# A change to a kernel

A Trainium2 kernel in Tile. Each change is traced through the code before it is run; then its result is given, and at the end why.

## The inputs

From the reference program:

~~~python
D_MODEL = 1024
BATCH = 1
SEQ = 512
DEPTH = 1
MEM_LEN = 256
MIX_WIDTH = D_MODEL
HGRN_WIDTH = MIX_WIDTH // 2
MLSTM_WIDTH = MIX_WIDTH - HGRN_WIDTH
HGRN_HEADS = 4
HGRN_HEAD_DIM = HGRN_WIDTH // HGRN_HEADS
MLSTM_HEADS = 4
MLSTM_HEAD_DIM = MLSTM_WIDTH // MLSTM_HEADS
CONV_WIDTH = 5
XATTN_HEADS = 4
XATTN_HEAD_DIM = D_MODEL // XATTN_HEADS
D_FF = 4 * D_MODEL
CHUNK = 64
NORM_EPS = 1e-6
MLSTM_FGATE_BIAS = 3.0
IN_SPLITS = (HGRN_WIDTH, HGRN_WIDTH, HGRN_WIDTH, HGRN_WIDTH, HGRN_WIDTH,
             MLSTM_WIDTH, MLSTM_WIDTH, MLSTM_WIDTH, MLSTM_WIDTH,
             MLSTM_HEADS, MLSTM_HEADS, MLSTM_HEADS, MLSTM_HEADS)
D_IN = 5 * HGRN_WIDTH + 4 * MLSTM_WIDTH + 4 * MLSTM_HEADS
kernel_name = "bidir_hgrn2_mlstm_hybrid_encoder"
_drawn_inputs = setup_inputs
def setup_inputs(seed: int = 0) -> dict:
    key = jax.random.key(seed)
    ks = jax.random.split(key, 20)
    def nrm(k, shape, scale):
        return jax.random.normal(k, shape, jnp.float32) * scale
    def gain(k, shape):
        return 1.0 + 0.05 * jax.random.normal(k, shape, jnp.float32)
    fgate_offset = jnp.concatenate([jnp.zeros((D_IN - 2 * MLSTM_HEADS,), jnp.float32),
                                    jnp.full((2 * MLSTM_HEADS,), MLSTM_FGATE_BIAS, jnp.float32)])
    return {
        "x": nrm(ks[0], (BATCH, SEQ, D_MODEL), 1.0),
        "mem": nrm(ks[1], (BATCH, MEM_LEN, D_MODEL), 1.0),
        "norm_mix": gain(ks[2], (DEPTH, D_MODEL)),
        "norm_xattn": gain(ks[3], (DEPTH, D_MODEL)),
        "norm_mem": gain(ks[4], (DEPTH, D_MODEL)),
        "norm_mlp": gain(ks[5], (DEPTH, D_MODEL)),
        "norm_final": gain(ks[6], (D_MODEL,)),
        "w_in": nrm(ks[7], (DEPTH, D_MODEL, D_IN), D_MODEL ** -0.5),
        "b_in": nrm(ks[8], (DEPTH, D_IN), 0.02) + fgate_offset,
        "hgrn_lb_logits": nrm(ks[9], (2, DEPTH, HGRN_WIDTH), 0.5),
        "hgrn_norm": gain(ks[10], (DEPTH, HGRN_WIDTH)),
        "mlstm_conv_w": nrm(ks[11], (DEPTH, CONV_WIDTH, 2 * MLSTM_WIDTH), CONV_WIDTH ** -0.5),
        "mlstm_conv_b": nrm(ks[12], (DEPTH, 2 * MLSTM_WIDTH), 0.02),
        "mlstm_norm": gain(ks[13], (DEPTH, MLSTM_WIDTH)),
        "w_out": nrm(ks[14], (DEPTH, MIX_WIDTH, D_MODEL), MIX_WIDTH ** -0.5),
        "w_xq": nrm(ks[15], (DEPTH, D_MODEL, D_MODEL), D_MODEL ** -0.5),
        "w_xkv": nrm(ks[16], (DEPTH, D_MODEL, 2 * D_MODEL), D_MODEL ** -0.5),
        "w_xo": nrm(ks[17], (DEPTH, D_MODEL, D_MODEL), D_MODEL ** -0.5),
        "w_up": nrm(ks[18], (DEPTH, D_MODEL, D_FF), D_MODEL ** -0.5),
        "w_down": nrm(ks[19], (DEPTH, D_FF, D_MODEL), D_FF ** -0.5),
    }
def setup_inputs(seed=0):
    import zlib
    import numpy as np
    out = dict(_drawn_inputs(seed))
    spreads = {}
    factors = {'norm_xattn': 8.0,
     'norm_mem': 8.0,
     'hgrn_norm': 2.713,
     'mlstm_conv_b': 8.0,
     'mlstm_norm': 3.136,
     'norm_mlp': 6.197}
    for name, (base, spread) in spreads.items():
        noise = np.random.default_rng([zlib.crc32(name.encode()), seed]).standard_normal(out[name].shape)
        drawn = base * np.exp(spread * noise) if base else spread * noise
        out[name] = __import__('jax').numpy.asarray(drawn.astype(out[name].dtype))
    for name, factor in factors.items():
        out[name] = (out[name] * factor).astype(out[name].dtype)
    return out
~~~

## The kernel

This version passes the check below. Parts that the changes do not touch are left out, as marked.

~~~python
from contextlib import ExitStack
from itertools import chain
import numpy as np
import concourse.bass as bass
import concourse.tile as tile
from concourse import mybir
from concourse._compat import with_exitstack
F32 = mybir.dt.float32
F32R = mybir.dt.float32r
U8 = mybir.dt.uint8
AF = mybir.ActivationFunctionType
ALU = mybir.AluOpType
AX = mybir.AxisListType
PSUM = bass.MemoryType.PSUM
P = 128
S = 512
D = 1024
M = 256
KT = D // P
# ... lines 20 to 34 left out
LEVELS = (1, 2, 4, 8, 16, 32, 64)
def _split_order():
# ... lines 37 to 40 left out
    seq = t("in", 0, 1536) + [("d", "gate", 0, 0)]
    for g in (0, 512, 1024, 2048):
        seq += d("in", g, 2)
    for g in (0, 512, 1024):
        seq += d("in", g + 256, 2)
    seq += d("in", 2304, 2) + d("in", 2560, 2) + d("in", 3072, 2)
    seq += t("in", 0, 3584) + d("in", 4096, 2) + d("in", 4352, 2)
    seq += d("in", 2816, 2) + d("in", 3328, 2)
    seq += d("kv", 0, 8) + t("kv", 0, 1024) + t("kv", 0, 1536)
    seq += t("out", 0, 0) + t("out", 0, 512)
    seq += d("xq", 0, 8)
    seq += t("xo", 0, 0) + t("xo", 4, 512, 2)
    for f in range(4):
        for g in range(2):
            seq += d("up", 1024 * f + 256 * g, 2) + d("up", 1024 * f + 512 + 256 * g, 2)
        seq += [("t", "down", 8 * f + 2 * g + k, 0) for g in range(2) for k in (0, 4)]
        seq += [("t", "down", 8 * f + 2 * g + 4, 512) for g in range(2)]
    seq += [("t", "down", 8 * f + 2 * g, 512) for f in range(4) for g in range(2)]
    seq += t("xo", 0, 512, 2)
    return seq
SEQ = _split_order()
SIDX = {key: i for i, key in enumerate(SEQ)}
NSTREAM = SIDX["d", "up", 0, 0]
@with_exitstack
def trunk(ctx: ExitStack, tc: tile.TileContext, x, mem, wpk, vec, cst, lmask, rmask, rows, out):
# ... lines 66 to 71 stand in the diff
    cnt = [0]
    def nm(s):
        cnt[0] += 1
        return f"{s}_{cnt[0]}"
    def T(tag, w, bufs, dt=F32):
        return (sb if w == 516 else big).tile([P, w], dt, tag=tag, name=nm(tag), bufs=bufs)
    def mmb():
        return psm.tile([P, 512], F32, tag="mm", name=nm("mm"))
    def smb():
        return pss.tile([P, 512], F32, tag="sm", name=nm("sm"))
    def tiny(w):
        return sb.tile([P, w], F32, tag=f"tiny{w}", name=nm("tiny"), bufs=2 if w == 8 else 6)
    def ap(t, off, *dims):
        a = t[:, :]
        return bass.AP(a.tensor, a.offset + off, [list(a.ap[0])] + [list(d) for d in dims])
    A16 = lambda: T("as", 2624, 2)
    A4 = lambda dt=F32: T("a4", 1024, 10, dt)
    T2 = lambda: T("t2", 516, 5)
    G4 = lambda dt=F32: T("gate", 1024, 2, dt)
    RG = lambda: T("rg", 1024, 1)
    VV = lambda: T("vv", 516, 8)
    XT = lambda: [T("xT", 4096, 2, F32R) for _ in range(2)]
    YT1 = lambda dt=F32R: T("yT", 1024, 8, dt)
# ... lines 95 to 102 stand in the diff
    xfull = [xin[t // 2][:, (t % 2) * 1280:(t % 2) * 1280 + 1025] for t in range(4)]
    xtile = [z[:, 0:1024] for z in xfull]
    misc = sb.tile([P, 64], F32, name="misc")
    nh = misc[:, 0:1]
    nh0 = misc[:, 1:2]
    ones = T2()
    gp.memset(ones[:, 0:P], 1.0)
    gp.memset(nh0, -0.5)
    for t in range(4):
        gp.memset(xfull[t][:, 1024:1025], float(np.sqrt(EPS * D)))
    nh_made = sc.activation(nh, nh0, AF.Copy)
    def behind(a, b):
        tc.add_manual_dep(a.ins, b.ins.name, mybir.DependencyInfo(mybir.DependencyClass.NoSync, mybir.DependencyReason.DATA),
                          reason="order of an engine")
# ... lines 117 to 120 left out
    behind(nc.scalar.dma_start(out=cs, in_=cst[:, 0:NC1]), row_load)
# ... lines 122 to 125 left out
    def keep_busy(n):
        for _ in range(n):
# ... lines 128 to 130 left out
    with tc.manual_schedule(engines={mybir.EngineType.PE}):
        keep_busy(6)
        spread(0)
        keep_busy(4)
    def small_setup():
# ... lines 136 to 145 stand in the diff
        sc.activation(le, le, AF.Exp)
        v.reciprocal(lr, le)
        v.tensor_tensor(out=le, in0=le, in1=lr, op=ALU.mult)
        v.tensor_tensor(out=lb[:, 0:8], in0=le, in1=le, op=ALU.subtract)
        v.tensor_scalar(out=lb[:, 8:16], in0=lb[:, 0:8], scalar1=-1.0, scalar2=1.0, op0=ALU.mult, op1=ALU.add)
# ... lines 151 to 153 left out
    selr = sb.tile([P, 8], F32R, name="selr")
    lb = misc[:, 10:26]
    negb = misc[:, 2:10]
    def rstd_of(ss, w, n):
# ... lines 158 to 160 left out
        gp.tensor_tensor(out=r, in0=ms, in1=nh.to_broadcast([P, w]), op=ALU.pow)
# ... lines 162 to 165 left out
    def tick():
        for _ in range(rate[0]):
            tick1()
    def tick1():
        if chains:
            turn[0] += 1
            g = chains[turn[0] % min(2, len(chains))]
            try:
                next(g)
# ... lines 175 to 183 left out
    def load(i):
        if i >= NSTREAM or i in st_tiles:
            return
        t = T("st", 1024, 3)
        nc.sync.dma_start(out=t, in_=wpk[i])
        st_tiles[i] = t
    def split(i):
# ... lines 191 to 194 left out
        hi, lo = T("wh", 1024, 3, F32R), T("wl", 1024, 3, F32R)
        made = split_out(hi, lo, s)
        hl_tiles[i] = (hi, lo)
        return made[1]
    def weights(key):
        i = SIDX[key]
        with (tc.high_priority() if i > 2 else ExitStack()):
# ... lines 202 to 208 stand in the diff
        pe.matmul(ps, lhsT=ah, rhs=bh, start=first, stop=False)
        pe.matmul(ps, lhsT=ah, rhs=bl, start=False, stop=False)
        pe.matmul(ps, lhsT=al, rhs=bh, start=False, stop=last)
    def xk(tiles, n=512):
        o = []
        for k in range(8):
            t = tiles[k // 4]
            b = (k % 4) * 2 * n
            o.append((t[:, b:b + n], t[:, b + n:b + 2 * n]))
        return o
    def proj_d(mat, c0, xs, n=512, count=2):
        for j in range(count):
# ... lines 221 to 227 left out
            yield ps
            tick()
    def proj_t(mat, k0, c0, xs, ntile=4, pre=None, late=False):
        acc = [mmb() for _ in range(ntile)]
        def part(t, q, w):
            for k in range(2):
                kk = 2 * q + k
                xh, xl = xs[kk][0][:, t * P:t * P + P], xs[kk][1][:, t * P:t * P + P]
                z = slice(k * 512, k * 512 + 512)
                mm3(acc[t], xh, xl, w[0][:, z], w[1][:, z], kk == 0, kk == 7)
        for q in range(2 if late else 3):
            w = weights(("t", mat, k0 + 2 * q, c0))
            for t in range(ntile):
                part(t, q, w)
                if t % 2 == 1:
                    tick()
        if pre is not None:
            pre()
        tail = [(q, weights(("t", mat, k0 + 2 * q, c0))) for q in range(2 if late else 3, 4)]
        for t in range(ntile):
            for q, w in tail:
                part(t, q, w)
            yield t, acc[t]
# ... lines 251 to 263 left out
    def x_stat(t):
        ss = tiny(1)
        if t == 0:
            s0, s1 = tiny(1), tiny(1)
            sc.activation(junk[:, 512:1025], xfull[t][:, 512:1025], AF.Square, scale=1.0 / 32, accum_out=s1)
            xg = xfull[t][:, 0:512]
            v.scalar_tensor_tensor(out=junk0[:, 0:512], in0=xg, scalar=1.0 / D, in1=xg, op0=ALU.mult, op1=ALU.mult, accum_out=s0)
            v.tensor_tensor(out=ss, in0=s0, in1=s1, op=ALU.add)
# ... lines 272 to 274 left out
        gp.tensor_tensor(out=rx[t], in0=ss, in1=nh, op=ALU.pow)
# ... lines 276 to 282 left out
    def x_split(t, g):
        p3 = tp[t, g][:, :].rearrange("p (k t) -> p k t", t=P)
        split_out(ap(xT[g], t * P, [1024, 4], [1, P]), ap(xT[g], 512 + t * P, [1024, 4], [1, P]), p3)
    acc_v = [mmb() for _ in range(4)]
# ... lines 287 to 341 left out
    def bias_row(i):
        b = T2()
        nc.sync.dma_start(out=b[:, 0:512], in_=rows[1 + i // 2:2 + i // 2, (i % 2) * 512:(i % 2) * 512 + 512].to_broadcast([P, 512]))
# ... lines 345 to 348 left out
    for t, ps in enumerate(acc_v):
# ... lines 350 to 352 left out
        vh.append(d)
    ys = [None] * 8
    def hgrn_evac(p, which, psums, st):
        for j, ps in psums:
            h = 2 * p + j
            if which == 0:
                sg = T2()
                bq = vc[:, V_Q + h:V_Q + h + 1]
                sc.activation(sg[:, 0:512], ps, AF.Sigmoid, bias=bq)
                qt = T2()
                v.scalar_tensor_tensor(out=qt[:, 0:512], in0=ps, scalar=bq, in1=sg[:, 0:512], op0=ALU.add, op1=ALU.mult)
                st[h] = {"q": qt}
            else:
                dr = which - 1
                s_ = st[h]
# ... lines 368 to 375 left out
                oml, lbc = lb[:, 8 + c:9 + c], lb[:, c:c + 1]
                v.tensor_scalar(out=sg, in0=sg, scalar1=oml, scalar2=lbc, op0=ALU.mult, op1=ALU.add)
                v.tensor_scalar(out=kk, in0=kk, scalar1=oml, scalar2=None, op0=ALU.mult)
    def hgrn_pair(p):
# ... lines 380 to 402 stand in the diff
                                tc.add_manual_dep(mm.ins, o.ins.name,
                                                  mybir.DependencyInfo(mybir.DependencyClass.NoSync, mybir.DependencyReason.DATA),
                                                  reason="both heads together")
        def kcomb(j, L):
            return sc.activation(kc[j].rearrange("p (b e j) -> p b e j", e=2, j=L),
# ... lines 408 to 439 stand in the diff
                for c in range(3):
# ... lines 441 to 448 stand in the diff
                ps = smb()
                for c in range(3):
                    z = slice(c * P, c * P + P)
                    pe.matmul(ps[:, z], lhsT=kT[j][dr][:, z], rhs=vh[dr + c][:, h * P:h * P + P], start=True, stop=True)
                c = 2 * dr
                sc.activation(St[j][dr][:, c * P:c * P + P], ps[:, c * P:c * P + P], AF.Copy)
                for n in range(2):
                    o, c = c, c + (-1 if dr else 1)
                    z = dr * 640 + c * P
                    v.scalar_tensor_tensor(out=St[j][dr][:, c * P:c * P + P], in0=St[j][dr][:, o * P:o * P + P], scalar=f[j][:, z:z + 1],
                                           in1=ps[:, c * P:c * P + P], op0=ALU.mult, op1=ALU.add)
            yield
        outs = []
        for j, h in enumerate(hs):
            ps = smb()
            for t in range(4):
                z = slice(t * P, t * P + P)
                terms = [(A[j][:, z], vh[t][:, h * P:h * P + P])]
                if t > 0:
                    terms.append((q2[j][:, 512 + t * P:640 + t * P], St[j][0][:, t * P - P:t * P]))
                if t < 3:
                    terms.append((q2[j][:, z], St[j][1][:, z]))
                for n, (a, b) in enumerate(terms):
                    pe.matmul(ps[:, z], lhsT=a, rhs=b, start=n == 0, stop=n == len(terms) - 1)
            o = T2()
            sc.activation(o[:, 0:512], ps, AF.Copy)
            outs.append(head_out(o, hst[h]["gate"], V_HN + h, h))
            next(outs[j])
            if j == 1:
                scored.add(p)
            yield
        for g in outs:
            yield from g
    def update(q2, k, f, L):
        nb = 512 // (2 * L)
        qa = ap(q2, 0, [512 + L, 2], [2 * L, nb], [1, L])
        ta = ap(f, 512 + L, [-(512 + L), 2], [2 * L, nb], [0, L])
        op = v.tensor_tensor(out=qa, in0=qa, in1=ta, op=ALU.mult)
        ka = ap(k, 0, [512 + L, 2], [2 * L, nb], [1, L])
        tb = ap(f, L, [512 - L, 2], [2 * L, nb], [0, L])
        v.tensor_tensor(out=ka, in0=ka, in1=tb, op=ALU.mult)
        fa = ap(f, 0, [512, 2], [2 * L, nb])
        fb = ap(f, L, [512, 2], [2 * L, nb])
        v.tensor_tensor(out=fa, in0=fa, in1=fb, op=ALU.mult)
        return [op]
    def head_out(o, gate, gcol, idx):
        junk = T2()
# ... lines 496 to 499 left out
        r, _ = rstd_of(ss, 4, P)
        v.tensor_tensor(out=o[:, 0:512].rearrange("p (t e) -> p t e", e=P),
                        in0=o[:, 0:512].rearrange("p (t e) -> p t e", e=P),
                        in1=r.unsqueeze(2).to_broadcast([P, 4, P]), op=ALU.mult)
        yield
        ps = smb()
# ... lines 506 to 510 left out
        split_out(ys[idx][0], ys[idx][1], gate)
        yield
# ... lines 513 to 516 left out
        ps = mmb()
# ... lines 518 to 524 left out
    def gates_chain():
        grow = ml["grow"]
        ps = smb()
        for t in range(4):
            pe.transpose(ps[:, t * P:t * P + P], grow[:, t * P:t * P + P], ident)
        gt = sb.tile([P, 64], F32, name="gt")
# ... lines 531 to 550 left out
        for _ in range(4):
            yield
# ... lines 553 to 555 left out
        for i, c in enumerate((C_INC, C_SUF, C_ISUF, C_PRE, C_ONE)):
            pe.matmul(pb[:, i * 32:i * 32 + 32], lhsT=tri[:, c:c + P], rhs=lf, start=True, stop=True)
        bd = sb.tile([P, 128], F32, name="bd")
# ... lines 559 to 562 left out
        for dr in range(2):
            v.tensor_tensor(out=bg(0, dr), in0=igd(dr), in1=pg(2 * dr, dr), op=ALU.subtract)
            v.tensor_tensor(out=bg(1, dr), in0=igd(dr), in1=pg(2 * dr + 1, dr), op=ALU.add)
        for dr in range(2):
# ... lines 567 to 569 left out
        yield
        lp = A4()
        gp.memset(lp[:, 0:512], 0.0)
        for dr in range(2):
            v.tensor_copy(ap(lp, dr * 32, [P, 4], [1, 4]), ap(lf, dr * 4, [8, 4], [1, 4]))
            v.tensor_copy(ap(lp, 64 + dr * 32, [P, 4], [1, 4]), igd(dr))
        ps = smb()
# ... lines 577 to 579 left out
        sc.activation(lrow[0:64, 0:512], ps[0:64, :], AF.Copy)
        sc.activation(grow[0:64, 0:512], ps[64:128, :], AF.Copy)
        rm = lp[:, 512:1024]
        nc.sync.dma_start(out=rm[0:64, 0:512], in_=rmask)
        yield
        fm = A4()
        Fr, mr = fm[:, 0:512], fm[:, 512:1024]
        gp.memset(Fr[0:64, 0:512], 0.0)
        gp.memset(mr[0:64, 0:512], 0.0)
        def rows_ap(t, dr):
# ... lines 590 to 592 left out
            return bass.AP(a.tensor, a.offset + 511, [list(a.ap[0]), [-1, 512]])
        for dr in range(2):
            v.tensor_tensor_scan(out=rows_ap(mr, dr), data0=rows_ap(lrow, dr), data1=rows_ap(grow, dr),
                                 initial=0.0, op0=ALU.add, op1=ALU.max)
        yield
        for dr in range(2):
            v.tensor_tensor_scan(out=rows_ap(Fr, dr), data0=rows_ap(rm, dr), data1=rows_ap(lrow, dr),
                                 initial=0.0, op0=ALU.mult, op1=ALU.add)
        yield
        ps = smb()
        for t in range(4):
            pe.transpose(ps[:, t * 64:t * 64 + 64], mr[0:64, t * P:t * P + P], ident[0:64, 0:64])
        em = sb.tile([P, 32], F32, name="em")
        sc.activation(em[:, :].rearrange("p (w g h) -> p w g h", g=2, h=4), ap(ps, 0, [64, 4], [32, 2], [1, 4]), AF.Exp, scale=-1.0)
        ml["em"] = em
        mc = sb.tile([P, 32], F32, name="mc")
        sc.activation(mc[:, :].rearrange("p (w g h) -> p w g h", g=2, h=4), ap(ps, 0, [64, 4], [32, 2], [1, 4]), AF.Copy)
        pm = smb()
        for dr in range(2):
# ... lines 612 to 616 left out
        for dr in range(2):
# ... lines 618 to 634 left out
        for t, ps in proj_t("in", 0, 3584, xs):
# ... lines 636 to 659 left out
    def mlstm_chain(h, gate):
        q, k = mq[h][:, 0:512], mq[h][:, 512:1024]
        St = A16()
# ... lines 663 to 665 left out
        kw = lambda dr: St[:, 1032 + dr * 388:1032 + dr * 388 + 384]
        cst_ = lambda c, dr: St[:, 1032 + dr * 388 + c * 129:1032 + dr * 388 + c * 129 + 129]
        for dr in range(2):
# ... lines 669 to 686 left out
        ps = smb()
# ... lines 688 to 690 left out
        for dr in range(2):
# ... lines 692 to 694 left out
        for dr in range(2):
# ... lines 696 to 698 left out
        for dr in range(2):
# ... lines 700 to 702 left out
        for dr in range(2):
# ... lines 704 to 744 left out
        for j, ps in enumerate(proj_d("in", c0, xs)):
# ... lines 746 to 782 left out
    for t in range(2):
# ... lines 784 to 791 left out
        r, _ = rstd_of(ss, 1, D)
# ... lines 793 to 798 left out
    for k in range(8):
        ps = smb()
# ... lines 801 to 803 left out
        hi, lo = ms[k]
# ... lines 805 to 808 left out
    kT = [A4(F32R) for _ in range(4)]
    for i in range(4):
        for j, ps in enumerate(proj_d("kv", 256 * i, ms, 256)):
            split_out(kT[i][:, j * 512:j * 512 + 256], kT[i][:, j * 512 + 256:j * 512 + 512], ps[:, :256])
    mvx = {}
    for c in range(2):
        for t, ps in proj_t("kv", 0, 1024 + 512 * c, ms, 2):
            d = A4(F32R)
            split_out(d[:, 0:512], d[:, 512:1024], ps)
# ... lines 818 to 827 left out
    def stats(ssum, t, c):
        junk = T2()
        return sc.activation(junk[:, 0:512], xr[t, c], AF.Square, accum_out=ssum[:, 2 * t + c:2 * t + c + 1])
    def proj_res(mat, k0, src, tgt, st, pre=None, late=False):
        for c in range(2):
            for t, ps in proj_t(mat, k0, 512 * c, src, pre=pre if c == 0 else None, late=late and c == 0):
                v.tensor_tensor(out=xr[t, c], in0=ps, in1=xr[t, c], op=ALU.add)
                stats(st, t, c)
                transp(tgt, t, c)
    def transp(tgt, t, c):
        dst, gcol = tgt
        ps = smb()
        for k in range(4):
            pe.transpose(ps[:, k * P:k * P + P], xr[t, c][:, k * P:k * P + P], ident)
        for k in range(4):
            g = vc[:, gcol + 4 * c + k:gcol + 4 * c + k + 1]
            hi = dst[c][:, k * 1024 + t * P:k * 1024 + t * P + P]
            lo = dst[c][:, k * 1024 + 512 + t * P:k * 1024 + 512 + t * P + P]
            sc.activation(hi, ps[:, k * P:k * P + P], AF.Copy, scale=g)
            v.scalar_tensor_tensor(out=lo, in0=ps[:, k * P:k * P + P], scalar=g, in1=hi.bitcast(F32), op0=ALU.mult, op1=ALU.subtract)
    def rstd_tok(st, n=1.0):
        s4 = tiny(4)
        v.tensor_tensor(out=s4[:, :].unsqueeze(2), in0=ap(st, 0, [2, 4], [1, 1]), in1=ap(st, 1, [2, 4], [1, 1]), op=ALU.add)
        ms_ = tiny(4)
        v.tensor_scalar(out=ms_, in0=s4, scalar1=1.0 / D, scalar2=EPS, op0=ALU.mult, op1=ALU.add)
# ... lines 853 to 859 left out
    gp.tensor_tensor(out=esc[:, 0:4], in0=ms1, in1=nh.to_broadcast([P, 4]), op=ALU.pow)
# ... lines 861 to 864 left out
    def xattn_chain(h):
        sp = [smb(), smb()]
        for t in range(4):
            ps = sp[t // 2][:, (t % 2) * 256:(t % 2) * 256 + 256]
            for j in range(2):
                qh, ql = qd[h][j][:, t * P:t * P + P], qd[h][j][:, 512 + t * P:512 + t * P + P]
                kh, kl = kT[h][:, j * 512:j * 512 + 256], kT[h][:, j * 512 + 256:j * 512 + 512]
                mm3(ps, qh, ql, kh, kl, j == 0, j == 1)
        mx, sm, rs = tiny(4), tiny(4), tiny(4)
        prs = []
        for u in range(2):
            v.tensor_reduce(out=mx[:, 2 * u:2 * u + 2], in_=sp[u][:, :].rearrange("p (t k) -> p t k", k=256), op=ALU.max, axis=AX.X)
            v.tensor_tensor(out=mx[:, 2 * u:2 * u + 2], in0=mx[:, 2 * u:2 * u + 2], in1=esc[:, 4 + 2 * u:6 + 2 * u], op=ALU.mult)
            pr = T2()
# ... lines 879 to 886 left out
            prs.append(pr)
        yield
# ... lines 889 to 894 left out
        for j in range(2):
            split_out(pT[:, j * 1024:j * 1024 + 512], pT[:, j * 1024 + 512:j * 1024 + 1024], pp[j])
        yield
        for j in range(2):
# ... lines 899 to 905 left out
            split_out(d[:, 0:512], d[:, 512:1024], ps)
# ... lines 907 to 910 left out
            sa = T2()[:, 0:512]
            if h < 2:
# ... lines 913 to 915 left out
                sc.activation(o, ps, AF.Copy)
                v.tensor_tensor(out=sa[:, 0:256], in0=o[:, 0:256], in1=o[:, 256:512], op=ALU.subtract)
                split_out(y1, z1, sa[:, 0:256])
                sta_o[2 * h + j]["P7"] = (y1, z1)
# ... lines 920 to 924 left out
            s4 = T2()[:, 0:256]
# ... lines 926 to 928 left out
            split_out(ya[:, 0:512], ya[:, 512:1024], sa)
            split_out(y1, z1, s4)
            e["P5"], e["P6"] = [(ya[:, u:u + 256], ya[:, 512 + u:768 + u]) for u in (0, 256)]
            e["P3"] = (y1, z1)
            for u, nme in enumerate(("P2", "P4")):
                e[nme] = (d[:, u * 256:u * 256 + 256], d[:, 512 + u * 256:768 + u * 256])
    of, one = {}, {}
    sta_o = [{} for _ in range(4)]
    JOBS = [(p, g) for p in ("P1", "P7", "P2", "P5", "P6", "P3", "P4") for g in range(2)]
    jobs_hl, sums, q_made = {}, {}, [None]
    def block(f, g, kh, c):
        return SIDX["t", "down" if f >= 0 else "xo", max(f, 0) * 8 + 2 * g + 4 * kh, 512 * c]
    def sum_loads(nme):
        if nme == "T3":
            t2 = [G4()[:, :] for _ in range(2)]
        else:
            t = A16()
            t2 = [t[:, g * 1024:g * 1024 + 1024] for g in range(2)]
        for i, b in enumerate(((0, 1), (1, 1)) if nme == "T3" else ((0, 1), (0, 0))):
            for g in range(2):
                sums[nme, g] = t2[g]
                add_block(t2[g], block(-1, g, *b), i > 0)
    def add_block(dst, idx, accumulate=True):
        kw = dict(accum_op=ALU.add) if accumulate else {}
        return gp.dma_start(out=dst, in_=wpk[idx], **kw)
    PLAIN = {"P1": (0, 0), "P2": (1, 0), "P3": (1, 1)}
    SUMS = {"P6": "T3", "P5": "U", "P7": "T3", "P4": "T3"}
    def job(n):
# ... lines 957 to 959 left out
        if p in PLAIN:
            i = block(-1, g, *PLAIN[p])
            split(i)
            return hl_tiles[i]
        if n not in jobs_hl:
            s_ = sums[SUMS[p], g]
            hi, lo = T("wh", 1024, 3, F32R), T("wl", 1024, 3, F32R)
            made = split_out(hi, lo, s_)
            if n == 2:
                for a, b in zip(made, q_made[0]):
                    behind(a, b)
            jobs_hl[n] = (hi, lo)
            if p == "P7":
                add_block(s_, block(-1, g, 0, 0))
            if p == "P6":
                add_block(s_, block(-1, g, 1, 0))
        return jobs_hl[n]
# ... lines 977 to 1036 stand in the diff
    INTO = {True: INTO, False: {**INTO, "P6": [(2, 1, -1), (0, 1, -1)], "P7": [(2, 1, -1), (2, 0, 1)]}}
    LAST = {True: {("P2", 0, 0), ("P3", 0, 1), ("P4", 2, 0), ("P7", 2, 1)}, False: {("P2", 0, 0), ("P3", 0, 1), ("P4", 2, 0), ("P6", 2, 1)}}
    def by_blocks(st, sta, banks, done, ready=None, after=None):
        mlp = st >= 0
        user = {"P1": 0, "P2": 1, "P5": 2, "P6": 0, "P3": 2, "P7": 0 if mlp else 3, "P4": 0}
        opens = {"P1", "P2", "P5"} if mlp else {"P1", "P2", "P5", "P7"}
        jobs = MORDER[st] if mlp else JOBS
        held = {}
        def product(p, g, u, w, first, end):
            for k in range(2):
# ... lines 1047 to 1049 left out
                fl = dict(skip_group_check=True)
# ... lines 1051 to 1054 left out
            if after is not None:
                after()
        def ahead(n):
            if mlp:
                return mahead(len(JOBS) * st + n)
            with tc.high_priority():
                for m in range(n, n + 3):
                    job(m)
                i = max(hl_tiles)
                for m in range(i + 1, i + 4):
                    load(m)
# ... lines 1066 to 1074 stand in the diff
                done(t0 + u, c, held[user[p]][u], sign, (p, t0, c) in LAST[mlp])
        n = 0
        while n < len(jobs):
            p, g = jobs[n]
            if ready is not None:
# ... lines 1080 to 1082 left out
            if p == "P4":
# ... lines 1084 to 1097 left out
    for h in range(4):
# ... lines 1099 to 1101 left out
        for ps in proj_d("xq", 256 * h, x2):
            d = YT1()
            q_made[0] = split_out(d[:, 0:512], d[:, 512:1024], ps)
            qd[h].append(d)
        chains.append(xattn_chain(h))
    st2 = misc[:, 34:42]
    x3T = XT()
    def heads_in(p, g):
        if (p, g) in (("P1", 1), ("P7", 1), ("P2", 0)):
# ... lines 1111 to 1113 left out
        if (p, g) == ("P5", 0):
            drain()
    later = []
    def after_product():
        for w in list(later):
# ... lines 1119 to 1122 left out
    fx, rt, sraw = {}, {}, [None]
    def add_out(t, c, ps, sign, last):
# ... lines 1125 to 1132 left out
        if (t, c) == (2, 0):
            turn_x2[0] = [smb(), smb()]
            later.append([1, lambda: flip(turn_x2[0], (2,), 0)])
        elif (t, c) == (3, 0):
            later.append([0, lambda: flip(turn_x2[0], (3,), 0)])
            later.append([1, lambda: norm_half(1)])
        elif t % 2:
            later.append([0 if (t, c) == (1, 1) else 3, lambda: flip([smb(), smb()], (t - 1, t), c)])
            if (t, c) == (1, 1):
                later.append([1, lambda: norm_half(0)])
    turn_x2 = [None]
    def flip(banks, ts, c):
        for i, ps in enumerate(banks):
# ... lines 1146 to 1153 left out
        with (tc.high_priority() if (t, c) == (3, 0) else ExitStack()):
            for kk in range(4):
                sc.activation(fx[t // 2, c][:, kk * 256:kk * 256 + 256], banks[kk // 2][:, (kk % 2) * 256:(kk % 2) * 256 + 256], AF.Copy,
# ... lines 1157 to 1162 left out
    def rstd_half(u):
        s2_, m2_ = tiny(2), tiny(2)
        a = ap(st2, 4 * u, [2, 2], [1, 1])
        b = ap(st2, 4 * u + 1, [2, 2], [1, 1])
# ... lines 1167 to 1177 stand in the diff
        v.tensor_tensor(out=z.rearrange("p (k t) -> p k t", t=256), in0=z.rearrange("p (k t) -> p k t", t=256),
                        in1=r.unsqueeze(1).to_broadcast([P, 2, 256]), op=ALU.mult)
    def part_split(p, x, h):
        z = slice(h * 512, h * 512 + 512)
        split_out(xf[p][0][:, z], xf[p][1][:, z], x[:, z])
    def norm_half(u):
        ps = smb()
        for t in range(2):
            pe.transpose(ps[:, t * P:t * P + P], rt[u][:, t:t + 1].to_broadcast([P, P]), ident)
        with tc.high_priority():
            sc.activation(rrow[:, u * 256:u * 256 + 256], ps[:, 0:256], AF.Copy)
            for p, x in ((("P1", fx[0, 0]), ("P2", fx[0, 1])) if u == 0 else (("P5", sraw[0]),)):
# ... lines 1190 to 1198 left out
        split_out(*xf["P3"], x3_)
        split_out(*xf["P6"], d)
# ... lines 1201 to 1203 left out
        split_out(*xf["P7"], x1)
        for h in range(2):
            times_r(x4, 1, h)
        split_out(*xf["P4"], x4)
    for p in range(4):
        sta_o[p]["P1"] = tuple(t[:, 0:256] for t in os_[p])
    ctx.enter_context(tc.manual_schedule(engines={mybir.EngineType.PE}))
    xf = {}
    for i, p in enumerate(("P1", "P2", "P5", "P4")):
        xf[p] = [x3T[i // 2][:, (i % 2) * 2048 + z:(i % 2) * 2048 + z + 1024] for z in (0, 1024)]
    for p in ("P3", "P6", "P7"):
# ... lines 1215 to 1220 stand in the diff
        (nc.scalar if t == 3 else nc.sync).dma_start(out=out[t * P:t * P + P, first * 512:first * 512 + 512], in_=xr[t, first])
        z = xr[t, o]
        ends[t][0] = v.scalar_tensor_tensor(out=z, in0=z, scalar=r, in1=gfin[:, o * 512:o * 512 + 512], op0=ALU.mult, op1=ALU.mult)
        nc.sync.dma_start(out=out[t * P:t * P + P, o * 512:o * 512 + 512], in_=z)
    st3 = misc[:, 42:50]
    pieces, half, ends, s_last = {}, {}, {}, [None]
    def add_to(t, c, ps, sign, fin=False):
# ... lines 1228 to 1232 left out
        if t == 3 and t in pieces:
            behind(s_last[0], added)
            behind(ends[2][1], squared)
        if t not in pieces:
            pieces[t] = c
            half[t] = tiny(1)
            v.tensor_scalar(out=half[t], in0=st3[:, 2 * t + c:2 * t + c + 1], scalar1=1.0 / D, scalar2=EPS, op0=ALU.mult, op1=ALU.add)
# ... lines 1240 to 1242 left out
        s_last[0] = v.tensor_scalar(out=s1, in0=st3[:, 2 * t + c:2 * t + c + 1], scalar1=1.0 / D, scalar2=half[t], op0=ALU.mult, op1=ALU.add)
        if t == 3:
            behind(ends[2][0], s_last[0])
        gp.tensor_tensor(out=r, in0=s1, in1=nh, op=ALU.pow)
        finish(t, r, pieces[t])
    gfin = None
    def up(st):
        A, B, C, y, forms = {}, {}, {}, {}, {}
        fl = dict(skip_group_check=True)
        def square(t, src):
            sc.activation(t, src, AF.Relu)
            sc.activation(t, t, AF.Square)
        def form(p, g, src, buf):
            t = buf(F32R)
            split_out(t[:, 0:512], t[:, 512:1024], src)
            forms[p, g] = t
        def first(g):
            v.tensor_tensor(out=y[3, g], in0=y[2, g], in1=y[3, g], op=ALU.subtract)
            form("P5", g, y[3, g], A4)
        def second(g):
            v.tensor_tensor(out=y[3, g], in0=y[3, g], in1=y[0, g], op=ALU.subtract)
            form("P6", g, y[3, g], A4)
# ... lines 1265 to 1267 left out
        def fourth(g):
            v.tensor_tensor(out=y[0, g], in0=y[0, g], in1=y[2, g], op=ALU.subtract)
            form("P7", g, y[0, g], A4)
        yt = lambda dt: YT1(dt)
        for n, (p, g) in enumerate(MORDER[st]):
            hi, lo = mahead(len(JOBS) * st + n)
            if p == "P1":
                A[g] = smb()
            if p == "P2":
                B[g] = mmb()
            if p == "P5":
                C[g] = mmb()
            ps = B[g] if p == "P2" else C[g] if p in ("P5", "P3") else A[g]
            xh, xl = xf[p]
            for k in range(2):
                o = ps[:, k * 256:k * 256 + 256]
                for kt in range(4):
                    z = slice(k * 512 + kt * P, k * 512 + kt * P + P)
                    m = slice(kt * 256, kt * 256 + 256)
                    new = k == kt == 0 and p in ("P1", "P2", "P5")
                    pe.matmul(o, lhsT=hi[:, z], rhs=xh[:, m], start=new, stop=False, **fl)
                    pe.matmul(o, lhsT=hi[:, z], rhs=xl[:, m], start=False, stop=False, **fl)
                    pe.matmul(o, lhsT=lo[:, z], rhs=xh[:, m], start=False, stop=kt == 3, **fl)
                after_product()
            if p == "P1":
                y[0, g] = msum[g][:, 2048:2560]
                sc.activation(y[0, g], ps, AF.Copy)
# ... lines 1295 to 1298 left out
            elif p == "P5":
                y[3, g] = T2()[:, 0:512]
                sc.activation(y[3, g], ps, AF.Copy)
            elif p == "P6":
                y[1, g] = rrow[:, (1 - g) * 512:(1 - g) * 512 + 512]
                sc.activation(y[1, g], ps, AF.Copy)
            if p in ("P3", "P6") and {("P3", g), ("P6", g)} <= set(MORDER[st][:n + 1]):
# ... lines 1306 to 1309 left out
            if p == "P7":
                v.tensor_tensor(out=y[3, g], in0=y[3, g], in1=ps, op=ALU.subtract)
                square(y[3, g], y[3, g])
                form("P4", g, y[3, g], A4)
            elif p == "P4":
                y[2, g] = T2()[:, 0:512]
# ... lines 1316 to 1321 left out
        sta = [{} for _ in range(4)]
# ... lines 1323 to 1327 left out
        def ready(p, g):
            for at, fn in ((("P5", 0), second), (("P2", 0), third), (("P6", 0), fourth)):
# ... lines 1330 to 1335 left out
    for f in range(4):
        sta, ready = up(2 * f)
        if f == 3:
            gfin = RG()
            nc.sync.dma_start(out=gfin, in_=rows[3:4, :].to_broadcast([P, D]))
        by_blocks(2 * f + 1, sta, (sm2, mm2, sm2), lambda t, c, ps, sign, last: add_to(t, c, ps, sign, f == 3 and last), ready)
def _consts():
# ... lines 1343 to 1355 left out
    lmask = np.zeros((P, len(LEVELS) * P), np.float32)
    for n, L in enumerate(LEVELS):
        lmask[:, n * P:n * P + P] = (tau // (2 * L) == s // (2 * L)) & (tau // L != s // L)
# ... lines 1359 to 1362 left out
def kernel(**inputs):
# ... lines 1364 to 1368 left out
    mats = {"in": g["w_in"][0], "kv": g["w_xkv"][0], "out": g["w_out"][0], "xq": g["w_xq"][0],
            "xo": g["w_xo"][0], "up": g["w_up"][0], "down": g["w_down"][0]}
    b_in = g["b_in"][0]
    wg = np.zeros((D, P), f32)
# ... lines 1373 to 1377 left out
    wpk = np.empty((len(SEQ), P, 1024), f32)
    for i, (kind, m, k0, c0) in enumerate(SEQ):
        W = mats[m]
        if kind == "d":
            wpk[i] = W[:, c0:c0 + P].reshape(8, P, P).transpose(1, 0, 2).reshape(P, 1024)
        else:
            wpk[i] = W[k0 * P:k0 * P + 256, c0:c0 + 512].reshape(2, P, 512).transpose(1, 0, 2).reshape(P, 1024)
# ... lines 1385 to 1412 left out
    for name, a in (("x", x), ("mem", mem), ("wpk", wpk), ("vec", vec), ("cst", cst),
# ... lines 1414 to 1416 left out
        args.append(nc.dram_tensor(f"in_{name}", a.shape, mybir.dt.from_np(a.dtype), kind="ExternalInput").ap())
# ... lines 1418 to 1422 left out
~~~

## The check

Each version is built for the chip and then run in the instruction-level simulator with its race detector on. The run must end, and the outputs must be finite and agree with the reference within bounds. A version can fail by a data race, a semaphore race, a deadlock, NaN or inf, wrong values, a read of memory that it has not written, or a refusal by the build. The simulator fills memory that was never written with NaN and refuses most reads of bytes that still belong to an earlier tile. Tile gives a tile its slot at its first write; tiles of one tag take their slots in the order in which the code first writes them, while other ready work may be reordered; a deadlock over slots is found when the kernel is built.

## Change 1, to the kernel above

~~~diff
--- before.py
+++ after.py
@@ -66,6 +66,7 @@
     nc = tc.nc
     big = ctx.enter_context(tc.tile_pool(name="big", bufs=1))
     sb = ctx.enter_context(tc.tile_pool(name="sb", bufs=1))
+    hbm = ctx.enter_context(tc.tile_pool(name="hbm", bufs=1, space=bass.MemoryType.DRAM))
     psm = ctx.enter_context(tc.tile_pool(name="psm", bufs=4, space=PSUM))
     pss = ctx.enter_context(tc.tile_pool(name="pss", bufs=4, space=PSUM))
     v, sc, gp, pe = nc.vector, nc.scalar, nc.gpsimd, nc.tensor
@@ -95,8 +96,8 @@
     hl = lambda t: (t[:, 0:512], t[:, 512:1024])
     cs = sb.tile([P, NC1], F32, name="cs")
     vc = sb.tile([P, NV], F32, name="vc")
-    NLV = len(LEVELS) - 1
-    lm = sb.tile([P, NLV * 64], U8, name="lm")
+    NLV = len(LEVELS) - 2
+    lm = sb.tile([P, NLV * 32], U8, name="lm")
     ident = cs[:, C_ID:C_ID + P]
     grow1 = RG()
     xin = [A16(), A16()]
@@ -136,10 +137,10 @@
         lmf = A4()
         nc.sync.dma_start(out=vc, in_=vec)
         nc.sync.dma_start(out=lmf[:, 0:len(LEVELS) * P], in_=lmask)
-        for j in range(2):
-            a = lmf[64 * j:64 * j + 64, 64 * j:NLV * P]
-            v.tensor_copy(lm[64 * j:64 * j + 64, :].rearrange("p (l t) -> p l t", t=64),
-                          bass.AP(a.tensor, a.offset, [list(a.ap[0]), [P, NLV], [1, 64]]))
+        for j in range(4):
+            a = lmf[32 * j:32 * j + 32, 32 * j:NLV * P]
+            v.tensor_copy(lm[32 * j:32 * j + 32, :].rearrange("p (l t) -> p l t", t=32),
+                          bass.AP(a.tensor, a.offset, [list(a.ap[0]), [P, NLV], [1, 32]]))
         le, lr = tiny(8), tiny(8)
         lg = vc[:, V_LB:V_LB + 8]
         v.tensor_tensor(out=le, in0=lg, in1=lg, op=ALU.subtract)
@@ -202,7 +203,45 @@
             for n in range(i, i + 3):
                 split(n)
             load(i + 3)
+        if i > 3:
+            next(form_steps, None)
         return hl_tiles[i]
+    mforms = {}
+    def mblock(st, g, kh, c):
+        f = st // 2
+        if st % 2:
+            return wpk[SIDX["t", "down", f * 8 + 2 * g + 4 * kh, 512 * c]]
+        i = SIDX["d", "up", 0, 1024 * f + 512 * c + 256 * g]
+        return wpk[i:i + 2, :, kh * 512:kh * 512 + 512].rearrange("n p c -> p n c")
+    def mfill(eng, dst, st, g, b, accumulate=False):
+        kw = dict(accum_op=ALU.add) if accumulate else {}
+        if st % 2 == 0:
+            dst = dst.rearrange("p (n c) -> p n c", n=2)
+        return eng.dma_start(out=dst, in_=mblock(st, g, *b), max_dma_last_dim=4096, **kw)
+    def make_forms():
+        def steps(st):
+            f = {}
+            for g in range(2):
+                for p in ("P5", "P7", "P6", "P4"):
+                    f[p, g] = mforms[st, p, g] = hbm.tile([P, 1024], F32, tag=f"f{st}{p}{g}", name=f"form_{st}_{p}_{g}")
+            for g in range(2):
+                for p in ("P5", "P7"):
+                    yield lambda: mfill(nc.sync, f[p, g][:, :], st, g, (0, 1))
+            for g in range(2):
+                yield lambda: mfill(gp, f["P5", g][:, :], st, g, (0, 0), True)
+                yield lambda: mfill(gp, f["P7", g][:, :], st, g, (1, 1), True)
+            for src, dst, b in (("P7", "P6", (0, 0)), ("P6", "P4", (1, 0))):
+                for g in range(2):
+                    yield lambda: nc.sync.dma_start(out=f[dst, g][:, :], in_=f[src, g][:, :], max_dma_last_dim=4096)
+                for g in range(2):
+                    yield lambda: mfill(gp, f[dst, g][:, :], st, g, b, True)
+        for s0 in range(0, 8, 2):
+            for a, b in zip(steps(s0), steps(s0 + 1)):
+                a()
+                yield 1
+                b()
+                yield 1
+    form_steps = make_forms()
     def split_out(dst_hi, dst_lo, src):
         return sc.activation(dst_hi, src, AF.Copy), v.tensor_tensor(out=dst_lo, in0=src, in1=dst_hi.bitcast(F32), op=ALU.subtract)
     def mm3(ps, ah, al, bh, bl, first, last):
@@ -380,23 +419,24 @@
         hs = (2 * p, 2 * p + 1)
         q, f, k = [[hst[h][n] for h in hs] for n in ("q", "f", "k")]
         q2 = [A4(), A4()]
-        A = [A16(), A16()]
-        D = A[0][:, 2048:2560]
-        kc = [A[1][:, 2048:2560], T2()[:, 0:512]]
+        w0, w1 = A16(), A16()
+        A = [w0[:, 0:512], w0[:, 512:1024]]
+        D = w1[:, 2048:2304]
+        kc = [w1[:, 1536:2048], T2()[:, 0:512]]
         ready = [None, None]
         for j in range(2):
             v.tensor_tensor(out=q2[j][:, 0:512], in0=q[j][:, 0:512], in1=f[j][:, 512:1024], op=ALU.mult)
             v.tensor_tensor(out=q2[j][:, 512:1024], in0=q[j][:, 0:512], in1=f[j][:, 0:512], op=ALU.mult)
             v.tensor_tensor(out=kc[j], in0=k[j][:, 0:512], in1=k[j][:, 512:1024], op=ALU.add)
-        def part(t, off, step, i):
-            a = t[64 * i:64 * i + 64, off:off + 64]
-            return bass.AP(a.tensor, a.offset, [list(a.ap[0]), [step, 4], [1, 64]])
-        def scores(ps, rhs):
+        def part(t, off, step, i, b):
+            a = t[b * i:b * i + b, off:off + b]
+            return bass.AP(a.tensor, a.offset, [list(a.ap[0]), [step, 8], [1, b]])
+        def scores(ps, rhs, b=32):
             for j in range(2):
                 for w in range(4):
-                    for i in range(2):
-                        z = j * 256 + w * 64
-                        mm = pe.matmul(ps[64 * i:64 * i + 64, z:z + 64], lhsT=kc[j][:, w * P + 64 * i:w * P + 64 * i + 64],
+                    for i in range(P // b):
+                        z = (j * 4 + w) * b
+                        mm = pe.matmul(ps[b * i:b * i + b, z:z + b], lhsT=kc[j][:, w * P + b * i:w * P + b * i + b],
                                        rhs=rhs(j, w * P, i), start=True, stop=True)
                         if ready[1] is not None and j == w == i == 0:
                             for o in ready[1]:
@@ -408,32 +448,33 @@
                                  ap(k[j], 0, [2 * L, 512 // (2 * L)], [512 + L, 2], [1, L]), AF.Copy)
         yield
         ps = smb()
-        scores(ps, lambda j, o, i: q[j][:, o + 64 * i:o + 64 * i + 64])
-        sc.activation(D, ps, AF.Copy)
+        scores(ps, lambda j, o, i: q[j][:, o + 32 * i:o + 32 * i + 32])
+        sc.activation(D, ps[:, 0:256], AF.Copy)
         for j in range(2):
             ready[j] = [kcomb(j, 1)]
         yield
         for li, L in enumerate(LEVELS):
             ps = smb()
-            if L < 64:
-                scores(ps, lambda j, o, i: ap(q2[j], o + 64 * i, [2 * L, 64 // (2 * L)], [512 + L, 2], [1, L]))
+            if L < 32:
+                scores(ps, lambda j, o, i: ap(q2[j], o + 32 * i, [2 * L, 32 // (2 * L)], [512 + L, 2], [1, L]))
             else:
-                scores(ps, lambda j, o, i: q2[j][:, o + (1 - i) * 576:o + (1 - i) * 576 + 64])
+                scores(ps, lambda j, o, i: q2[j][:, o + (i ^ 1) * L + (512 if i % 2 == 0 else 0):o + (i ^ 1) * L + (512 if i % 2 == 0 else 0) + L], L)
             for j in range(2):
                 ready[j] = update(q2[j], k[j], f[j], L)
                 if L < 64:
                     ready[j].append(kcomb(j, 2 * L))
-            if L < 64:
-                v.copy_predicated(D.rearrange("p (w t) -> p w t", t=64), lm[:, li * 64:li * 64 + 64].unsqueeze(1).to_broadcast([P, 8, 64]),
-                                  ps[:, :].rearrange("p (w t) -> p w t", t=64))
+            if L < 32:
+                v.copy_predicated(D.rearrange("p (w t) -> p w t", t=32), lm[:, li * 32:li * 32 + 32].unsqueeze(1).to_broadcast([P, 8, 32]),
+                                  ps[:, 0:256].rearrange("p (w t) -> p w t", t=32))
             else:
-                for j in range(2):
-                    for i in range(2):
-                        sc.activation(part(A[j], 64 * (1 - i), P, i), part(ps, j * 256, 64, i), AF.Copy)
+                for i in range(P // L):
+                    sc.activation(part(w0, L * (i ^ 1), P, i, L), part(ps, 0, L, i, L), AF.Copy)
             for _ in range(pace[0]):
                 yield
-        kT = [[A[j][:, 512 + dr * 384:896 + dr * 384] for dr in range(2)] for j in range(2)]
-        St = [[A[j][:, 1280 + dr * 384:1664 + dr * 384] for dr in range(2)] for j in range(2)]
+        kT = [[z[:, o + dr * 384:o + 384 + dr * 384] for dr in range(2)] for z, o in ((w0, 1024), (w1, 0))]
+        St = [[z[:, o + dr * 384:o + 384 + dr * 384] for dr in range(2)] for z, o in ((w0, 1792), (w1, 768))]
+        for i in range(4):
+            sc.activation(part(w0, 32 * i, P, i, 32), part(D, 0, 32, i, 32), AF.Copy)
         for j in range(2):
             for dr in range(2):
                 ps = smb()
@@ -441,8 +482,6 @@
                     z = dr * 640 + c * P
                     pe.transpose(ps[:, c * P:c * P + P], k[j][:, z:z + P], ident)
                 sc.activation(kT[j][dr], ps[:, 0:384], AF.Copy)
-            for i in range(2):
-                sc.activation(part(A[j], 64 * i, P, i), part(D, j * 256, 64, i), AF.Copy)
             yield
         for j, h in enumerate(hs):
             for dr in range(2):
@@ -977,60 +1016,34 @@
     two = lambda *ps: [(p, g) for p in ps for g in range(2)]
     seq = lambda s: [("P" + w[0], "ab".index(w[1])) for w in s.split()]
     MORDER = [seq("1a 2a 1b 2b 5a 5b 3a 6a 3b 7a 6b 4a 7b 4b")] + [two("P1", "P5", "P2", "P6", "P3", "P7", "P4"),
-              seq("1a 2a 5a 3a 5b 1b 6a 2b 7a 6b 4a 3b 7b 4b")] * 4
+              seq("1a 2a 5a 1b 3a 5b 6a 2b 7a 6b 4a 3b 7b 4b")] * 4
     MJ = [(st, p, g) for st in range(8) for p, g in MORDER[st]]
     mst, mhl, msum = {}, {}, []
-    def mblock(st, g, kh, c):
-        f = st // 2
-        if st % 2:
-            return wpk[block(f, g, kh, c)]
-        i = SIDX["d", "up", 0, 1024 * f + 512 * c + 256 * g]
-        return wpk[i:i + 2, :, kh * 512:kh * 512 + 512].rearrange("n p c -> p n c")
-    def mfill(eng, dst, st, g, b, accumulate=False):
-        kw = dict(accum_op=ALU.add) if accumulate else {}
-        if st % 2 == 0:
-            dst = dst.rearrange("p (n c) -> p n c", n=2)
-        return eng.dma_start(out=dst, in_=mblock(st, g, *b), **kw)
-    def chain_buf(st, g):
-        return msum[st % 2][:, g * 1024:g * 1024 + 1024]
-    def pair_buf(st, g):
-        return chain_buf(st + 1, g)
-    def sum_start(st, pair, gs, after=None):
-        if st < 8:
-            for i, b in enumerate(((0, 1), (1, 1) if pair else (0, 0))):
-                for g in gs:
-                    o = mfill(gp, (pair_buf if pair else chain_buf)(st, g), st, g, b, i > 0)
-                    if after is not None:
-                        behind(o, after)
     def mload(n):
-        if n < len(MJ) and n not in mst and MJ[n][1] in PLAIN:
+        if n < len(MJ) and n not in mst:
             st, p, g = MJ[n]
             mst[n] = T("st", 1024, 3)
-            mfill(nc.sync, mst[n][:, :], st, g, PLAIN[p])
+            if p in PLAIN:
+                mfill(nc.sync, mst[n][:, :], st, g, PLAIN[p])
+            else:
+                nc.sync.dma_start(out=mst[n], in_=mforms[st, p, g][:, :], max_dma_last_dim=4096)
     def msplit(n):
         if n >= len(MJ):
             return
         if n not in mhl:
-            st, p, g = MJ[n]
             mload(n)
-            src = mst[n][:, :] if p in PLAIN else (pair_buf if p == "P7" else chain_buf)(st, g)
             hi, lo = T("wh", 1024, 3, F32R), T("wl", 1024, 3, F32R)
-            split_out(hi, lo, src)
+            split_out(hi, lo, mst[n])
             mhl[n] = (hi, lo)
-            if p == "P5":
-                adds.append(mfill(gp, src, st, g, (1, 1), True))
-            if p == "P6":
-                mfill(gp, src, st, g, (1, 0), True)
-            if p in ("P7", "P4"):
-                sum_start(st + 1, p == "P4", (g,))
         return mhl[n]
-    adds = []
     def mahead(n):
         with tc.high_priority():
             for m in range(n, n + 3):
                 msplit(m)
             for m in range(n + 3, n + 7):
                 mload(m)
+        if n % 2:
+            next(form_steps, None)
         return mhl[n]
     INTO = {"P1": [(0, 0, 1)], "P2": [(0, 0, 1)], "P5": [(2, 1, 1)], "P6": [(0, 1, -1)], "P3": [(0, 1, 1)], "P7": [(2, 1, -1)],
             "P4": [(2, 0, 1)]}
@@ -1066,9 +1079,6 @@
                 for m in range(n + 3 - len(JOBS), n + 7 - len(JOBS)):
                     if m >= 0:
                         mload(m)
-            if n == 5:
-                msum.extend([A16(), A16()])
-                sum_start(0, False, (0, 1))
             return job(n)
         def finished(p, u):
             for t0, c, sign in INTO[mlp][p]:
@@ -1167,11 +1177,7 @@
         v.tensor_tensor(out=s2_[:, :].unsqueeze(2), in0=a, in1=b, op=ALU.add)
         v.tensor_scalar(out=m2_, in0=s2_, scalar1=1.0 / D, scalar2=EPS, op0=ALU.mult, op1=ALU.add)
         rt[u] = tiny(2)
-        pw = gp.tensor_tensor(out=rt[u], in0=m2_, in1=nh.to_broadcast([P, 2]), op=ALU.pow)
-        for a in adds:
-            behind(a, pw)
-        if u == 1:
-            sum_start(0, True, (0, 1), pw)
+        gp.tensor_tensor(out=rt[u], in0=m2_, in1=nh.to_broadcast([P, 2]), op=ALU.pow)
     def times_r(x, u, h):
         z = x[:, h * 512:h * 512 + 512]
         r = rrow[:, u * 256:u * 256 + 256]
@@ -1215,6 +1221,7 @@
         xf[p] = [YT1()[:, :], YT1()[:, :]]
     rrow = RG()
     by_blocks(-1, sta_o, (mm2, mm2, sm2, sm2), add_out, heads_in, after_product)
+    msum.extend([A16(), A16()])
     def finish(t, r, first):
         o = 1 - first
         ends[t] = [None, sc.activation(xr[t, first], xr[t, first], AF.Copy, scale=r)]
~~~

### Trace

1. The diff, hunk by hunk.
- `hbm` is a new DRAM pool.
- `lm` shrinks from 6×64 to 5×32 columns, and its fill goes from two 64-row blocks to four 32-row blocks.
- `weights` gains `next(form_steps, None)` for `i > 3`. `mblock` and `mfill` move up, with `max_dma_last_dim` added. `make_forms` builds 64 DRAM tiles.
- `hgrn_pair`: `A`, `D`, `kc`, `kT`, `St` are repacked into `w0`, `w1` (tag `as`). `scores` takes `b`, and the evacuation is regrouped.
- `MORDER`'s even stages after stage 0 are reordered. `mload` loads every job, the derived ones from `mforms`. `mahead` steps the generator when `n % 2`.
- `sum_start`, `adds` and their `behind` edges go. `msum.extend` moves after the xo `by_blocks`.

2. Mask. `NLV` = 5 covers levels 1 to 16. For j = 3 the slice is `lmf[96:128, 96:640]`; its last window starts at 96+4·128 = 608 and ends at 640, inside the slice. Both operands start on the same partition. `L < 32` reads `li` 0..4, so the width matches.

3. Does the repacking overlap? `w0`: A 0..1024, kT 1024..1792, St 1792..2560. `w1`: kT 0..768, St 768..1536, kc[0] 1536..2048, D 2048..2304. The width is 2624, so the regions are disjoint.

4. Block scores. At L=32 the rhs offsets are i=0: 544, i=1: 0, i=2: 608, i=3: 64, which is block i^1, from the upper half for even i. At L=64 they are 576 and 0, the same as the removed `(1 - i) * 576`. Output columns are (j·4+w)·b: last end 256 for b=32, 512 for b=64, inside one bank. Output partitions 0/32/64/96 are legal column tiles by the Trainium skill's TensorE page.
The evacuation writes row block i, column block i^1, over 8 windows of 128, which is A[0] and A[1] together. Adding the diagonal copies from `D` covers all sixteen 32×32 blocks of each window: diagonal, 32-neighbour, 64-neighbour. Nothing in A stays unwritten.

5. Closures. The lambdas in `steps` read `p`, `g`, `src`, `dst`, `b` late, but each is called while its generator is suspended at its own yield. `zip` advances the two stages' generators separately, each with its own cells. `a()` and `b()` therefore use the right values.
The even-stage `rearrange` gives [P, 2, 512] on both sides. The accumulates go through `gp`, as the Trainium skill's DMA page requires.

6. Are the forms written before they are read? Each `steps(st)` yields 4 fills + 4 accumulates + 2×(2 copies + 2 accumulates) = 16. A pair interleaves to 32 steps, and four pairs give 128. Each `next` issues exactly one. Stage 6's step k is global index 96+2k, stage 7's is 97+2k. k: 0-3 fills, 4-7 P5/P7 sums, 8-9 P6 copies, 10-11 P6 sums, 12-13 P4 copies, 14-15 P4 sums.

7. How many `next` calls come from `weights`? Through `xq`, `SEQ` holds 4+1+8+6+6+4+4+4 = 37 for in and gate, kv 16, out 8, xq 8, total 69, with the unseen `t` and `d` helpers taken at 4 entries by default and the given count, as their uses show. Indices above 3 give 65 if each key is asked for once. `proj_t` asks once per q; `proj_d`'s body is left out. The xo entries go through `job`, which calls `split` and not `weights`.

8. How many from `mahead`? It steps only on odd n, and there are 8×14 = 112 values of n, so 56 if each n is called once. Could `ahead` be called several times per job, for example once for each u? The removed lines answer for an ordinary job: `if n == 5: msum.extend([A16(), A16()])` sat in that function, so a second call at n=5 would have extended `msum` twice and run `sum_start` twice. Ordinary jobs therefore call it once. The P4 branch is left out and could add about one odd call per odd stage. The total is 65+56 = 121, short of 128, and no line drains the rest.

9. First trips. Stages 0 to 3 need 64 steps, and 65 are issued by the end of xq, before the MLP. Those forms are in place, and Tile tracks the DMA order through the DRAM tiles.

10. Middle trip, stage 4. P5a is n=58, loaded from `mahead(52)`, where 65+26 = 91 steps are issued. Its sum is index 64+8 = 72. P4a is n=66, loaded at `mahead(60)` with 95 issued; it needs index 92. Stage 4 holds.

11. Last even trip, stage 6 (n from 84), order 1a 2a 5a 1b 3a 5b 6a ...:
- 5a, n=86, loaded at `mahead(80)`: 65+40 = 105 issued, needs index 104. It just holds.
- 5b, n=89, loaded at `mahead(83)`: 65+41 = 106 issued, but its sum is index 108. The load reads only the first block, and the accumulate comes later in the code, so the dependency becomes a write after a read.
- 6a, n=90, loaded at `mahead(84)`: 65+42 = 107 issued. The copy that first writes `f["P6", 0]` is index 96+16 = 112 and its sum is index 116. The tile exists, since `hbm.tile` ran when `steps(6)` started, so there is no missing key, but nothing has written its DRAM bytes.

12. Can uncounted calls close this? Three extra P4 calls would make 110 at `mahead(84)`; 113 are needed merely to have the copy issued and 117 to have the sum. 4a (n=94, at `mahead(88)`) has 109 against 125. A repeated `weights` call in the left-out lines could change the total, but no printed line shows one. Tile cannot move a later-written write ahead of an earlier-written read to supply data.

13. Remaining places. `msum` is extended after the xo `by_blocks` and before `up(0)` first uses `msum[g][:, 2048:2560]`. The `behind(a, pw)` edges go together with `adds`. `max_dma_last_dim` is a builder argument on which the Trainium skill does not say anything.

14. Weighing. The hgrn regrouping closes in every line. The form schedule does not: by the printed counts, stage 6's P5 g=1 is loaded half-summed (finite and wrong), and its P6 g=0 is loaded before any write of its bytes. The unwritten read stops a run before outputs are compared, so it ranks first. NaN or wrong values are the alternatives if that read is let through. The forecast is a read of never-written memory, the residual doubt lying in the unseen callers.

Verdict before the run: it reads memory that it has not written, or goes out of bounds (chance of passing: 17 in 100).

### Result

The version produced NaN or inf.

~~~text
NonfiniteError: form_6_P6_0_6990 has 131072 nan elements, 100%
~~~

## Trying a fix

Step 11 found this: `form_6_P6_0` is its unwritten 6a form, and 131072 is 128 × 1024, the whole tile. The line `if n % 2:` starves the generator. Stepping at every `n` restores the lead and also mends the half-summed `form_6_P5_1` of that step.

~~~diff
--- before.py
+++ after.py
@@ -1043,6 +1043,5 @@
             for m in range(n + 3, n + 7):
                 mload(m)
-        if n % 2:
-            next(form_steps, None)
+        next(form_steps, None)
         return mhl[n]
     INTO = {"P1": [(0, 0, 1)], "P2": [(0, 0, 1)], "P5": [(2, 1, 1)], "P6": [(0, 1, -1)], "P3": [(0, 1, 1)], "P7": [(2, 1, -1)],
~~~

With about 65 steps from `weights`, all 128 are issued by `mahead(62)`, before stage 6's first load at `mahead(78)`. Stages 4 and 5 need 96 steps and have about 115 at `mahead(50)`. Each form is a DRAM tile of its own, so earlier issue takes no further slot. What remains is the denser stream of accumulating DMAs on the Pool queue, and whether the order of the last even stage or the regrouped scores hide another fault; both seem less likely than a pass. Chance of passing: 85 in 100.

The patched version passed the check.

The patched version passed in the simulator (no run on a chip), which confirms the stepping rate as the fault; it did not test `form_6_P5_1` by itself. The patch cures it: every form's last write comes before its load. Given up is the spread of the form DMAs over later MLP jobs. The step in `weights` could be raised instead. The 65 rests partly on left-out callers.

## Why change 1 failed

The deciding rule, from the code and Tile's order of accesses, is that a load from a DRAM tile gets only the writes that precede it in program order, so each write that completes a form must come before that form's load. Before the change `msplit` held that itself: it issued each further `mfill` right after the split that used the sum, so no count of calls was involved. A chip is harmed too (not run): it would multiply whatever bytes lay there.

The trace in hindsight. Step 11 decided it, naming the tile that the message names; its 107 against 112 and 116 recount. Step 14 is false in the outcome it ranks first, as is the verdict: the forecast was a failure reported as a read of never-written memory, while the reported event is NaN, which it held only as an alternative. Its words "before outputs are compared" are not refuted, since the message names an intermediate tile and not an output.

Steps 7 and 8 rested on left-out callers (65 and 56); the result supports them but does not fix them exactly.

The second fault, P5 with g = 1 loaded at 106 issued before its sum at index 108, is unreported. Stage 7, which the trace did not count, also loads too early: its P4 with g = 0 is job 110, loaded in `mahead(104)` with 117 issued, before its copy at index 121. The patched version lacks both: on the count of 65, all 128 steps are issued by `mahead(62)`.

To carry over. When a generator that fills buffers is advanced from scattered call sites, count the steps issued before each consuming load and compare with the last write that the load needs, through the final stage, not only the first ones.
